# A change to a kernel

A Trainium2 kernel in Tile for eight cores. Each change is traced through the code before it is run; then its result is given, and at the end why.

## The inputs

From the reference program:

~~~python
D_MODEL = 1024
BATCH = 1
SEQ = 1024
DEPTH = 2
CTX_LEN = 256
GRID_W = 64
EPS = 1e-6
MIN_FORGET = 1e-20
D_MIX = D_MODEL
HG_HEADS = 4
HG_DIM = 64
HG_WIDTH = HG_HEADS * HG_DIM
HG_CHUNK = 64
MLA_HEADS = 6
MLA_NOPE = 64
MLA_ROPE = 32
MLA_V = 64
MLA_Q_RANK = 256
MLA_KV_RANK = 128
MLA_WIDTH = MLA_HEADS * MLA_V
NA_HEADS = 6
NA_DIM = 64
NA_WIDTH = NA_HEADS * NA_DIM
NA_WIN_R = 8
NA_WIN_C = 16
HG_IN = 5 * HG_WIDTH
MLA_IN = MLA_Q_RANK + MLA_KV_RANK + MLA_ROPE
NA_IN = 3 * NA_WIDTH
D_IN = HG_IN + MLA_IN + NA_IN
ROPE_BASE = 10000.0
Q_BLOCK = 128
N_EXPERTS = 16
EC_CAPACITY = 2
F_EXPERT = 1024
kernel_name = 'hybrid_hgrn2_mla_natten_ec_dit'
_drawn_inputs = setup_float32
def setup_float32(seed: int = 0) -> dict:
    key = jax.random.key(0)
    ks = jax.random.split(key, 22)
    def nrm(k, shape, scale):
        return jax.random.normal(k, shape, jnp.float32) * scale
    return {
        'x': nrm(ks[0], (BATCH, SEQ, D_MODEL), 1.0),
        'c': nrm(ks[1], (BATCH, D_MODEL), 1.0),
        'ctx': nrm(ks[2], (BATCH, CTX_LEN, D_MODEL), 1.0),
        'c_ctx': nrm(ks[3], (D_MODEL,), 1.0),
        'ada_w': nrm(ks[4], (DEPTH, D_MODEL, 6 * D_MODEL), 0.5 * D_MODEL ** -0.5),
        'ada_b': nrm(ks[5], (DEPTH, 6 * D_MODEL), 0.02),
        'norm_mix_g': 1.0 + nrm(ks[6], (DEPTH, D_MODEL), 0.02),
        'norm_ffn_g': 1.0 + nrm(ks[7], (DEPTH, D_MODEL), 0.02),
        'w_in': nrm(ks[8], (DEPTH, D_MODEL, D_IN), D_MODEL ** -0.5),
        'hgrn_lb_logits': nrm(ks[9], (2, DEPTH, HG_WIDTH), 0.1),
        'hgrn_onorm_g': 1.0 + nrm(ks[10], (DEPTH, HG_DIM), 0.02),
        'mla_qnorm_g': 1.0 + nrm(ks[11], (DEPTH, MLA_Q_RANK), 0.02),
        'mla_w_uq': nrm(ks[12], (DEPTH, MLA_Q_RANK, MLA_HEADS * (MLA_NOPE + MLA_ROPE)), MLA_Q_RANK ** -0.5),
        'mla_kvnorm_g': 1.0 + nrm(ks[13], (DEPTH, MLA_KV_RANK), 0.02),
        'mla_w_ukv': nrm(ks[14], (DEPTH, MLA_KV_RANK, MLA_HEADS * (MLA_NOPE + MLA_V)), MLA_KV_RANK ** -0.5),
        'na_rpb': nrm(ks[15], (DEPTH, NA_HEADS, 2 * NA_WIN_R - 1, 2 * NA_WIN_C - 1), 0.1),
        'w_out': nrm(ks[16], (DEPTH, D_MIX, D_MODEL), D_MIX ** -0.5),
        'router_w': nrm(ks[17], (DEPTH, D_MODEL, N_EXPERTS), D_MODEL ** -0.5),
        'exp_w1': nrm(ks[18], (DEPTH, N_EXPERTS, D_MODEL, F_EXPERT), D_MODEL ** -0.5),
        'exp_w3': nrm(ks[19], (DEPTH, N_EXPERTS, D_MODEL, F_EXPERT), D_MODEL ** -0.5),
        'exp_w2': nrm(ks[20], (DEPTH, N_EXPERTS, F_EXPERT, D_MODEL), F_EXPERT ** -0.5),
        'final_norm_g': 1.0 + nrm(ks[21], (D_MODEL,), 0.02),
    }
def setup_float32(seed=0):
    import zlib
    import numpy as np
    out = dict(_drawn_inputs(seed))
    spreads = {}
    factors = {'ada_b': 2.783,
     'norm_mix_g': 7.059,
     'norm_ffn_g': 5.713,
     'hgrn_lb_logits': 6.769,
     'hgrn_onorm_g': 8.0,
     'mla_qnorm_g': 8.0,
     'mla_kvnorm_g': 8.0,
     'na_rpb': 8.0,
     'final_norm_g': 2.746}
    for name, (base, spread) in spreads.items():
        noise = np.random.default_rng([zlib.crc32(name.encode()), seed]).standard_normal(out[name].shape)
        drawn = base * np.exp(spread * noise) if base else spread * noise
        out[name] = __import__('jax').numpy.asarray(drawn.astype(out[name].dtype))
    for name, factor in factors.items():
        out[name] = (out[name] * factor).astype(out[name].dtype)
    return out
def setup_inputs():
    return {k: jnp.asarray(v).astype(jnp.bfloat16) for k, v in setup_float32(0).items()}
~~~

## The kernel

This version passes the check below. Parts that the changes do not touch are left out, as marked.

~~~python
import numpy as np
import ml_dtypes
import concourse.bass as bass
from concourse import mybir
from concourse.kernels.custom_comms import mesh
BF = mybir.dt.bfloat16
F32 = mybir.dt.float32
HF_ = mybir.dt.float16
I32 = mybir.dt.int32
ALU = mybir.AluOpType
ACT = mybir.ActivationFunctionType
AX = mybir.AxisListType
GROUPS = [list(range(8))]
LEVELS = [64, 32, 16, 8, 4, 2, 1]
EPS = 1e-6
LN8 = float(np.log(8.0))
SHARD = ("core_a", "core_b", "hbm")
C_Q, C_I, C_ZF, C_ZB, C_G = 0, 256, 512, 768, 1024
C_CQ, C_CKV, C_KR = 1280, 1536, 1664
C_NQ, C_NK, C_NV = 1696, 2080, 2464
def input_shard_spec():
    return {
        "x": (None, SHARD, None),
        "ctx": (None, SHARD, None),
        "ada_w": (None, None, SHARD),
        "ada_b": (None, SHARD),
        "exp_w1": (None, SHARD, None, None),
        "exp_w3": (None, SHARD, None, None),
        "exp_w2": (None, SHARD, None, None),
    }
def _tables():
# ... lines 32 to 38 left out
    R = np.zeros((2, 128, 8, 128), np.float32)
# ... lines 40 to 99 left out
    for c in range(8):
# ... lines 101 to 109 left out
        M = np.zeros((2, 16, 16))
        N = np.zeros((2, 16))
# ... lines 112 to 133 left out
def bc(ap, axis, n):
    a = ap.unsqueeze(axis)
    shp = list(a.shape)
    shp[axis] = n
    return a.to_broadcast(shp)
def kernel(tc, ins, outs, dbg=None):
    nc = tc.nc
    V, S, G, PE, SY = nc.vector, nc.scalar, nc.gpsimd, nc.tensor, nc.sync
# ... lines 142 to 147 left out
    def dump(name, ap, layer=0, want=0):
        if dbg is not None and name in dbg and layer == want:
            SY.dma_start(out=dbg[name][tuple(slice(None) for _ in dbg[name].shape)], in_=ap)
    import contextlib
    es = contextlib.ExitStack()
    with es:
        P = es.enter_context(tc.sbuf_pool(name="persist", bufs=1))
        D = es.enter_context(tc.tile_pool(name="dram", bufs=1, space=bass.MemoryType.DRAM))
        pid = SY.partition_id()
        vpid = V.partition_id()
        rows = P.tile([128, 128], BF, name="rows")
        rowsA = P.tile([44, 128], BF, name="rowsA")
        cb = P.tile([128, cb_np.shape[1]], BF, name="cb")
        cf = P.tile([128, cf_np.shape[1]], F32, name="cf")
        pcb = P.tile([128, 640], BF, name="pcb")
        pcf = P.tile([128, pcf_np.shape[2]], F32, name="pcf")
        win = P.tile([1, 2], I32, name="win")
# ... lines 165 to 168 left out
        crow = P.tile([16, 128], BF, name="crow")
# ... lines 170 to 189 left out
        def cbv(n):
            o, w = offs[n]
            return cb[:, o:o + w]
        identb, ones, rev = cbv("ident"), cbv("ones"), cbv("rev")
        id16 = P.tile([128, 128], HF_, name="id16")
# ... lines 195 to 205 left out
        xT = P.tile([128, 8, 160], F32, name="xT")
        BIG = float(2.0 ** 64)
        mod = P.tile([128, 2, 48, 2], F32, name="mod")
        rT = P.tile([128, 84], F32, name="rT")
        lbv = P.tile([128, 2, 4], F32, name="lbv")
        gA = P.tile([128, 2, 2, 8, 2], F32, name="gA")
        W = es.enter_context(tc.sbuf_pool(name="weights", bufs=1))
        def hold(t, src):
            SY.dma_start(out=t, in_=src)
        PIECES = {"C": ((C_NK, 768), (C_CKV, 160)), "A": ((0, 1024),), "B": ((C_G, 512), (C_NQ, 384))}
        def load_win(pool, l, nm, after=None, ready=None):
            src = i_["w_in"][l].rearrange("(k p) n -> p k n", p=128)
            t = pool.tile([128, 8, 1024], BF, name="w_in" + nm, tag="ring", bufs=3)
# ... lines 219 to 231 left out
        wkr = P.tile([128, 2, 8, 96], BF, name="wkr")
        dv = lambda t: t.rearrange("p k (a b c) -> p k a b c", a=2, b=2)
        def wkr_prep(eng, WC):
            kr0 = WC[:, :, 896:928]
            eng.tensor_copy(wkr[:, 0].rearrange("p k (r c) -> p k r c", r=3), bc(kr0, 2, 3))
            for b in range(2):
                for r_ in range(3):
                    eng.tensor_copy(dv(wkr[:, 1, :, 32 * r_:32 * r_ + 32])[:, :, :, b, :], dv(kr0)[:, :, :, 1 - b, :])
        ag = dict(repeat="R p f -> S p R f")
        def exchange(moves):
            with tc.collective(replica_groups=GROUPS, shared_outs=[m[0] for m in moves], sems=len(moves)) as cc:
                incs = [cc.remote_dma_broadcast_einops(o_, i2, remote_sem=sm_, **kw) for (o_, i2, kw), sm_ in zip(moves, cc.sems)]
                for (o_, _, _), sm_, inc in zip(moves, cc.sems, incs):
                    cc.wait_inc(sm_, inc, acquire=[o_])
        def load_wsmall(l, after=None):
            uqn = W.tile([128, 2, 384], BF, name="w_uqn", tag="w_uqn")
            uqr = W.tile([128, 2, 192], BF, name="w_uqr", tag="w_uqr")
            ukk = W.tile([128, 384], BF, name="w_ukk", tag="w_ukk")
            ukv = W.tile([128, 768], BF, name="w_ukv", tag="w_ukv")
            rw = W.tile([128, 8, 16], BF, name="rw", tag="rw")
# ... lines 252 to 262 left out
        def load_wout(l, after=None):
            t = W.tile([128, 8, 1024], BF, name="w_out", tag="w_out")
            if after is not None:
                hold(t[0:1, 0:8:4, 0:8], after)
            src = i_["w_out"][l].rearrange("(k p) n -> p k n", p=128)
            for k in range(0, 8, 4):
                SY.dma_start(out=t[:, k:k + 4], in_=src[:, k:k + 4])
            return t
        def load_ada(l, after=None):
            t = W.tile([128, 8, 1024], BF, name="aw", tag="w_out")
            if after is not None:
                hold(t[0:1, 0:8:4, 0:8], after)
            src = i_["ada_w"][l].rearrange("(k p) n -> p k n", p=128)
            for k in range(0, 8, 4):
                SY.dma_start(out=t[:, k:k + 4, 0:768], in_=src[:, k:k + 4])
            return t
        def load_exp(pool, tag, which, l, e, bufs, after=None):
            t = pool.tile([128, 8, 1024], BF, name=tag, tag=tag, bufs=bufs)
            if after is not None:
                hold(t[0:1, 0:8:4, 0:8], after)
            src = i_[which][l, e].rearrange("(k p) n -> p k n", p=128)
            for k in range(0, 8, 4):
                SY.dma_start(out=t[:, k:k + 4], in_=src[:, k:k + 4])
            return t
        def norm_stat(pool, pm, T, rs=None, eng=None):
            sq = pool.tile([128, 8, 160], BF, name="sq", tag="sq")
            rs = pool.tile([128, 160], F32, name="rs", tag="rs") if rs is None else rs
# ... lines 290 to 303 left out
        rs0 = P.tile([128, 160], F32, name="rs0")
        scr = D.tile([204, 64], BF, name="scr")
        RR = tc.sbuf_pool(name="ring0", bufs=1, side="right", reuse_waits="tile")
        ring = RR.__enter__()
        sT = P.tile([128, 2, 8], HF_, name="sT")
        def mod_layer(l, aw, Q, pm):
# ... lines 310 to 313 left out
            ms = Q.tile([128, 6, 2], F32, name=f"ms{l}")
            V.tensor_tensor(ms[:], pm, bc(rT[:, 72 + 6 * l:78 + 6 * l], 2, 2), ALU.add)
            mr = Q.tile([128, 8, 12], F32, name=f"mr{l}")
# ... lines 317 to 325 left out
        with tc.sbuf_pool(name="pro", bufs=1) as Q, tc.psum_pool(name="ps0", bufs=2) as ps:
            xin = Q.tile([128, 1024], BF, name="xin")
            cin = Q.tile([32, 1024], BF, name="cin")
            SY.dma_start(out=xin[:], in_=i_["x"][0])
            aw0 = W.tile([128, 8, 1024], BF, name="aw", tag="w_out")
# ... lines 331 to 337 left out
            for half in range(2):
                px = ps.tile([128, 8, 128], BF, name="px", tag="a")
# ... lines 340 to 348 left out
            zt = Q.tile([102, 128], BF, name="zt")
            V.memset(zt[:], 0.0)
            pc_ = ps.tile([128, 16], BF, name="pc_", tag="a")
            PE.transpose(pc_[:], crow[:], identb[0:16, 0:16])
            cT = Q.tile([128, 16], F32, name="cT")
            V.tensor_copy(cT[:], pc_[:])
            pr = ps.tile([128, 128], BF, name="pr", tag="a")
# ... lines 356 to 358 left out
            sE = Q.tile([128, 16], F32, name="sE")
# ... lines 360 to 363 left out
            norm_stat(Q, ps.tile([128, 2, 512], F32, name="pn", tag="b", bufs=1), 160, rs0, V)
            pm = ps.tile([128, 6, 2], F32, name="pm", tag="a")
# ... lines 366 to 372 left out
        def norm_mod(pool, ps, hp, l, j, T):
            xn = pool.tile([128, 8, 160], F32, name="xn", tag="xn")
# ... lines 375 to 379 left out
            hT = hp.tile([128, 8, 160], HF_, name="hT", tag="hT")
            hL = hp.tile([128, 8, 160], HF_, name="hL", tag="hL")
# ... lines 382 to 399 left out
            else:
                for k in range(8):
                    V.tensor_scalar(xn[:, k, m_], xT[:, k, m_], gm[:, k], None, ALU.mult)
                rs = norm_stat(pool, ps.tile([128, 2, 512], F32, name="pn", tag="mm"), T)
# ... lines 404 to 418 left out
        def residual(xc, src, l, r0, k, T):
            V.scalar_tensor_tensor(xT[:, k, 0:128], src[:, 0:128], mod[:, l, r0 + k, 0:1], xT[:, k, 0:128], ALU.mult, ALU.add)
            if T > 128:
                S.activation(xc[:, k], src[:, 128:160], ACT.Copy, scale=mod[:, l, r0 + k, 1:2])
                if k == 7:
                    V.tensor_tensor(xT[:, :, 128:160], xT[:, :, 128:160], xc[:], ALU.add)
        for l in range(2):
            cx = l == 0
            T = 160 if cx else 128
            w_uq, w_ukv, w_r = wsm0 if l == 0 else nxt[1]
            WA, WB, WC = win_t["A"], win_t["B"], win_t["C"]
            v3 = lambda t, n: t.rearrange("p (a b) -> p a b", a=n)
            wa = PE.value_load(win[0:1, 0:1], min_val=0, max_val=3)
            with tc.sbuf_pool(name=f"mix{l}", bufs=1, reuse_waits="tile") as X, \
                    tc.sbuf_pool(name=f"mixA{l}", bufs=1, reuse_waits="tile") as A:
                mixT = X.tile([128, 8, 160], HF_, name="mixT")
                r1 = X.tile([128, 8, 1920], HF_, name="r1")
                s2 = X.tile([128, 536], HF_, name="s2")
                r2 = X.tile([128, 8, 536], HF_, name="r2")
                qna = X.tile([128, 2, 6, 160], HF_, name="qna")
                qab = X.tile([128, 6, 160], HF_, name="qab")
                qr = X.tile([128, 6, 160], HF_, name="qr")
                Qin = X.tile([128, 640], HF_, name="Qin")
                oin = X.tile([128, 2, 160], F32, name="oin")
                gsl = X.tile([128, 2, 160], F32, name="gsl")
                qd = A.tile([128, 640], HF_, name="qd")
                kb = A.tile([128, 640], HF_, name="kb")
                vh = A.tile([128, 256], HF_, name="vh")
                vblk = A.tile([128, 256], HF_, name="vblk")
                Wl = A.tile([128, 8, 640], HF_, name="Wl")
                lfp = A.tile([128, 2, 640], HF_, name="lfp")
                with tc.psum_pool(name=f"psA{l}", bufs=4, reuse_waits="tile") as ps, \
                        tc.sbuf_pool(name=f"mixN{l}", bufs=1, reuse_waits="tile") as N:
                    def mm(name="mm"):
                        return ps.tile([128, 2, 512], F32, name=name, tag="mm")
                    def mmb(name="mmb", dt=HF_):
                        return ps.tile([128, 2, 1024], dt, name=name, tag="mm")
                    w_uqn, w_uqr, w_ukk = w_uq
                    wkv = w_ukv[:].rearrange("p (h f) -> p h f", h=6)
                    s1 = N.tile([128, 1920], HF_, name="s1")
                    if l == 0:
                        wkr_prep(G, WC)
                    def prepare():
                        G.memset(qna[:, 1], 0.0)
                        G.memset(qr[96:128], 0.0)
                        G.memset(s1[96:128, 1760:1920], 0.0)
                        G.memset(vblk[:], 0.0)
                    lastN = None
                    if l == 0:
                        prepare()
                    with tc.sbuf_pool(name=f"mixN1{l}", bufs=1, reuse_waits="tile") as N1:
                        hT, hL = norm_mod(N1, ps, N, l, 0, 160)
                    if l == 1:
# ... lines 472 to 477 left out
                    def proj(out, wsl, t0, t1, both=True):
                        hs = (hT, hL) if both else (hT,)
                        for i, hx in enumerate(hs):
                            for k in range(8):
                                PE.matmul(out, lhsT=wsl(k), rhs=hx[:, k, t0:t1], start=(k == 0 and i == 0),
                                          stop=(k == 7 and i == len(hs) - 1))
                    def projt(out, t0, t1, wsl, both=True):
                        hs = (hT, hL) if both else (hT,)
                        for i, hx in enumerate(hs):
                            for k in range(8):
                                PE.matmul(out, lhsT=hx[:, k, t0:t1], rhs=wsl(k), start=(k == 0 and i == 0),
                                          stop=(k == 7 and i == len(hs) - 1))
                    def projc(out, wsl, both=True):
                        hs = (hT, hL) if both else (hT,)
                        for i, hx in enumerate(hs):
                            for k in range(8):
                                for h in range(4):
                                    PE.matmul(out[32 * h:32 * h + 32], lhsT=hx[:, k, 128:160], rhs=wsl(k, h), start=(k == 0 and i == 0),
                                              stop=(k == 7 and i == len(hs) - 1), tile_position=(0, 32 * h), skip_group_check=True)
                    if l == 0:
# ... lines 498 to 500 left out
                        dl = N2.tile([128, 4], F32, name="dl")
# ... lines 502 to 511 left out
                    sqc = N.tile([128, 160], BF, name="sqc")
# ... lines 513 to 519 left out
                    rsc = N.tile([128, 160], F32, name="rsc")
                    S.activation(rsc[:], pc[:, 1, 0:160], ACT.Ln, bias=epst, scale=1.0 / 128)
                    S.activation(rsc[:], rsc[:], ACT.Exp, scale=-0.5)
                    tk = N.tile([128, 3, 160], F32, name="tk")
# ... lines 524 to 532 left out
                    if l == 1:
                        lbf = N.tile([128, 2, 640], F32, name="lbf")
                        lbx = N.tile([128, 128], F32, name="lbx")
# ... lines 536 to 561 left out
                    e_ = N2.tile([128, 640], F32, name="e_", tag="zf", bufs=2)
                    S.activation(e_[:], zf, ACT.Exp, scale=-1.0)
                    V.tensor_scalar(e_[:], e_[:], 1e20, None, ALU.min)
                    L_ = N2.tile([128, 640], F32, name="L_", tag="zf", bufs=2)
                    S.activation(L_[:], e_[:], ACT.Ln, bias=eighth, scale=0.125)
                    sg = N2.tile([128, 640], F32, name="sg", tag="sg")
                    S.activation(sg[:], L_[:], ACT.Exp, bias=mln8, scale=-1.0)
                    kt = N2.tile([128, 640], HF_, name="kt")
# ... lines 570 to 600 left out
                    sqq = N2.tile([128, 2, 160], BF, name="sqq")
# ... lines 602 to 609 left out
                    qn = N2.tile([128, 2, 2, 160], HF_, name="qn")
# ... lines 611 to 639 left out
                    wst = N2.tile([128, 640], F32, name="wst", tag="zf", bufs=2)[:].bitcast(HF_)[:, 0:640]
                    S.activation(wst, pst[:].rearrange("p a b -> p (a b)")[:, 0:640], ACT.Exp, scale=-1.0)
                    V.tensor_tensor(wst, wst, kt[:], ALU.mult)
                    wqs = N.tile([128, 12, 32], BF, name="wqs")
# ... lines 644 to 646 left out
                    wukT = N.tile([128, 3, 128], BF, name="wukT")
# ... lines 648 to 658 left out
                    qnp = N2.tile([128, 2, 3, 160], HF_, name="qnp")
# ... lines 660 to 671 left out
                    totf = N2.tile([128, 8], F32, name="totf")
# ... lines 673 to 688 left out
                    qrt = N2.tile([128, 2, 160], HF_, name="qrt")
# ... lines 690 to 714 left out
                    inc2 = c12.remote_dma_broadcast_einops(r2[:], s2[:], remote_sem=c12.sems[1], **ag)
                    c12.wait_inc(c12.sems[0], inc1, acquire=[r1[:]])
                    if l == 0:
                        aw1 = load_ada(1, r1[0:1, 6:8, 0:8].bitcast(BF))
# ... lines 719 to 754 left out
                with tc.sbuf_pool(name=f"mixB{l}", bufs=1, side="right", reuse_waits="tile") as X:
                    def St():
                        return ps.tile([128, 1536], F32, name="St", tag="St", bufs=1)
                    def Sn():
                        return ps.tile([128, 1024], F32, name="Sn", tag="Sn", bufs=1)
                    def Tt():
                        return ps.tile([128, 1024], HF_, name="Tt", tag="Tt", bufs=2)
                    def Mt():
                        return ps.tile([128, 512], F32, name="Mt", tag="Mt", bufs=1)
# ... lines 764 to 769 left out
                    for li in range(8):
                        if li < 7:
                            s = LEVELS[li]
                            hasctx = cx and s <= 16
                            Qp = A.tile([128, 640], HF_, name="Qp", tag="Qp", bufs=3)
                            Kp = A.tile([128, 640], HF_, name="Kp", tag="Kp", bufs=3)
# ... lines 776 to 811 left out
                    smS = A.tile([128, 5, 160], HF_, name="smS")
                    s16 = A.tile([128, 32], HF_, name="s16")
# ... lines 814 to 829 left out
                    Aa = A.tile([128, 544], HF_, name="Aa")
# ... lines 831 to 840 left out
                    dump("oin", oin[:], l)
                    c12.wait_inc(c12.sems[1], inc2, acquire=[r2[:]])
                    c12_.close()
                    st = X.tile([128, 64], F32, name="st")
                    nst = [0]
                    def softmax(Sp, nq, n, norm_):
                        j = nst[0]
                        nst[0] += 3
                        mx, sm, ri = st[0:nq, j:j + 1], st[0:nq, j + 1:j + 2], st[0:nq, j + 2:j + 3]
                        with tc.issue_after(lastH.ins) if j == 0 else contextlib.nullcontext():
                            V.tensor_reduce(mx, Sp, AX.X, ALU.max, negate=True)
                        Pt = X.tile([128, 1280], HF_, name="Pt", tag="Pt", bufs=3)
                        S.activation(Pt[0:nq, 0:n], Sp, ACT.Exp, bias=mx, accum_out=sm)
                        V.reciprocal(ri, sm)
                        if norm_:
                            V.tensor_scalar(Pt[0:nq, 0:n], Pt[0:nq, 0:n], ri, None, ALU.mult)
                        return Pt, ri
                    biasT = X.tile([128, 6, 640], BF, name="biasT")
# ... lines 859 to 861 left out
                    vna = X.tile([128, 2, 384], HF_, name="vna")
                    vcc = X.tile([128, 4, 256], HF_, name="vcc")
# ... lines 864 to 876 left out
                    ckt = X.tile([128, 10, 128], HF_, name="ckt")
                    for j in range(2):
                        tv = Tt()
                        for i in range(5):
                            R = 5 * j + i
# ... lines 882 to 884 left out
                    omix = X.tile([128, 768], HF_, name="omix")
                    def mkey(o_, a_):
                        if a_ < 2:
                            return r1[:, 4 * a_:4 * a_ + 4, o_:o_ + 128]
                        return r1[:, :, o_ + 128:o_ + 160]
                    def na_scores(h):
                        Sp = Sn()
                        for i in range(2):
                            PE.matmul(Sp[:, 0:512], lhsT=qna[:, i, h, 0:128], rhs=r1[:, bass.ds(wa, 4), h * 160:h * 160 + 128], start=(i == 0), stop=False)
                        PE.matmul(Sp[:, 0:512], lhsT=rev, rhs=biasT[:, h, 0:512], start=False, stop=True)
                        for i in range(2):
                            PE.matmul(Sp[:, 512:640], lhsT=qna[:, i, h, 0:128], rhs=r1[:, bass.ds(wa + 4, 1), h * 160:h * 160 + 128], start=(i == 0), stop=False, skip_group_check=True)
                        PE.matmul(Sp[:, 512:640], lhsT=rev, rhs=biasT[:, h, 512:640], start=False, stop=True, skip_group_check=True)
                        for i in range(2):
                            PE.matmul(Sp[:, 640:896], lhsT=qna[:, i, h, 0:128], rhs=nctx(h), start=(i == 0), stop=(i == 1), skip_group_check=True)
                        Pt, ri = softmax(Sp[:, 0:896], 128, 896, False)
                        return Pt, ri
                    def na_turn(h, Pt, ri):
                        tp = Tt()
                        for i in range(7):
                            PE.transpose(tp[:, i * 128:(i + 1) * 128], Pt[:, i * 128:(i + 1) * 128], ident)
                        PT = X.tile([128, 1280], HF_, name="PT", tag="PT", bufs=2)
                        S.copy(PT[:, 0:896], tp[:, 0:896])
                        return PT, ri
                    def vwin(i, h):
                        return r1[:, bass.ds(wa + i, 1), 960 + h * 64:1024 + h * 64] if i < 5 else vna[:, i - 5, h * 64:h * 64 + 64]
                    def na_out(h, PT, ri):
                        po_ = Mt()
                        for i in range(7):
                            PE.matmul(po_[:, 0:64], lhsT=PT[:, i * 128:(i + 1) * 128], rhs=vwin(i, h),
                                      start=(i == 0), stop=(i == 6))
                        V.tensor_scalar(omix[:, 384 + h * 64:448 + h * 64], po_[:, 0:64], ri, None, ALU.mult)
                    def ml_scores(h):
                        Sp = St()
                        for a_ in range(3):
                            n_ = slice(512 * a_, 512 * a_ + (512 if a_ < 2 else 256))
                            PE.matmul(Sp[:, n_], lhsT=qab[:, h, 0:128], rhs=mkey(1440, a_), start=True, stop=False)
                            PE.matmul(Sp[:, n_], lhsT=qab[:, h, 0:128], rhs=mkey(1600, a_), start=False, stop=False)
                            PE.matmul(Sp[:, n_], lhsT=qr[:, h, 0:128], rhs=mkey(1760, a_), start=False, stop=True)
                        Pt, ri = softmax(Sp[:, 0:1280], 128, 1280, False)
                        return Pt, ri
                    def ml_turn(h, Pt, ri):
                        PT = X.tile([128, 1280], HF_, name="PT", tag="PT", bufs=2)
                        for j in range(2):
                            tp = Tt()
                            for i in range(5):
                                PE.transpose(tp[:, i * 128:(i + 1) * 128], Pt[:, (5 * j + i) * 128:(5 * j + i + 1) * 128], ident)
                            if j == 0:
                                V.tensor_copy(PT[:, 0:640], tp[:, 0:640])
                            else:
                                S.copy(PT[:, 640:1280], tp[:, 0:640])
                        return PT, ri
                    def ml_out(h, PT, ri):
                        po_ = Mt()
                        for i in range(10):
                            PE.matmul(po_[:, 0:128], lhsT=ckt[:, i, :], rhs=PT[:, i * 128:(i + 1) * 128], start=(i == 0), stop=(i == 9))
                        ol = X.tile([128, 128], HF_, name="ol", tag="ol", bufs=2)
                        V.tensor_scalar(ol[:], po_[:, 0:128], 0.0625, None, ALU.mult)
                        pu = Mt()
                        PE.matmul(pu[:, 0:64], lhsT=ol[:], rhs=wkv[:, h, 64:128], start=True, stop=True)
                        V.tensor_scalar(omix[:, h * 64:h * 64 + 64], pu[:, 0:64], ri, 16.0, ALU.mult, ALU.mult)
# ... lines 946 to 961 left out
                    def cx_turn(u_, Pt, nq):
                        tp = Tt()
                        for i in range(2):
                            PE.transpose(tp[:, i * 128:i * 128 + nq], Pt[0:nq, i * 128:(i + 1) * 128], ident[0:nq, 0:nq])
                        PT = X.tile([128, 1280], HF_, name="PT", tag="PT", bufs=2)
                        v2 = lambda t: t.rearrange("p (a b) -> p a b", a=2)[:, :, 0:nq]
                        V.tensor_copy(v2(PT[:, 0:256]), v2(tp[:, 0:256]))
                        return PT, nq
                    def cx_out(u_, PT, nq):
# ... lines 971 to 980 left out
                        else:
# ... lines 982 to 984 left out
                            ol = X.tile([128, 128], HF_, name="ol", tag="ol", bufs=2)
# ... lines 986 to 993 left out
                    tsum = X.tile([128, 8, 8], F32, name="tsum")
                    tt_ = X.tile([128, 4, 16], F32, name="tt_")
                    Lg = X.tile([128, 16, 4], F32, name="Lg")
                    tmp = X.tile([128, 16, 16], F32, name="tmpL")
                    Wt = X.tile([128, 16, 4], HF_, name="Wt")
                    r2v = r2[:, :, 0:512].rearrange("p r (s e) -> p r s e", e=64)
                    if cx:
                        Lc = X.tile([128, 8, 4], F32, name="Lc")
                        Wc = X.tile([128, 8, 4], HF_, name="Wc")
                        Sc = X.tile([128, 8, 4, 64], HF_, name="Sc")
# ... lines 1004 to 1042 left out
                    def hg_norm():
                        sqo = X.tile([128, 2, 160], BF, name="sqo")
                        S.activation(sqo[:, :, 0:T], oin[:, :, 0:T], ACT.Square)
                        pr2 = Mt()
                        for g in range(2):
                            PE.matmul(pr2[:, g * 160:g * 160 + T], lhsT=blk, rhs=sqo[:, g, 0:T], start=True, stop=True)
                        ro = X.tile([128, 2, 160], F32, name="ro")
                        S.activation(ro[:, :, 0:T], v3(pr2[:, 0:320], 2)[:, :, 0:T], ACT.Ln, bias=epst, scale=1.0 / 64)
                        S.activation(ro[:, :, 0:T], ro[:, :, 0:T], ACT.Exp, scale=-0.5)
                        V.tensor_tensor(ro[:, :, 0:T], ro[:, :, 0:T], gsl[:, :, 0:T], ALU.mult)
                        V.scalar_tensor_tensor(mixT[:, 0:2, 0:T], oin[:, :, 0:T], rT[:, 70 + l:71 + l], ro[:, :, 0:T], ALU.mult, ALU.mult)
                    def mix_turn(b):
                        tp = Tt()
                        for i in range(2):
                            o_ = 384 * i + 128 * b
                            PE.transpose(tp[:, i * 128:(i + 1) * 128], omix[:, o_:o_ + 128], ident)
                        S.copy(mixT[:, 2 + b:8:3, 0:128], v3(tp[:, 0:256], 2))
# ... lines 1060 to 1071 left out
                    def mod1():
                        mod_layer(1, aw1, P, Mt()[:, 0:12].rearrange("p (a b) -> p a b", a=6))
                        wo.append(load_wout(0))
# ... lines 1075 to 1093 left out
                    xc = X.tile([128, 8, 32], F32, name="xc") if cx else None
                    psB.__exit__(None, None, None)
                    with tc.psum_pool(name=f"psC{l}", bufs=8, reuse_waits="tile") as ps:
                        for d_ in range(8):
                            pw = ps.tile([128, 512], F32, name="pw", tag="pw")
# ... lines 1099 to 1102 left out
            RR = tc.sbuf_pool(name=f"ring{l + 1}", bufs=1, side="right", reuse_waits="tile")
# ... lines 1104 to 1106 left out
            with tc.sbuf_pool(name=f"moe{l}", bufs=1, reuse_waits="tile") as X, \
                    tc.psum_pool(name=f"psD{l}", bufs=4, reuse_waits="tile") as ps:
                def mm(name="mm"):
                    return ps.tile([128, 2, 512], F32, name=name, tag="mm")
                def mmb(name="mmb", dt=HF_):
                    return ps.tile([128, 2, 1024], dt, name=name, tag="mm")
# ... lines 1113 to 1115 left out
                XT = [X.tile([128, 8, 160], HF_, name=f"XT{e}") for e in range(2)]
                gate = [X.tile([128, 2], F32, name=f"gate{e}") for e in range(2)]
                ohT = X.tile([128, 8, 2, 128], BF, name="ohT")
                ohr = X.tile([128, 8, 256], BF, name="ohr")
                y = [X.tile([128, 1024], HF_, name=f"y{e}") for e in range(2)]
                yc = [X.tile([128, 1024], HF_, name=f"yc{e}") for e in range(2)] if cx else None
                ohcT = X.tile([128, 2, 256], BF, name="ohcT") if cx else None
                with tc.sbuf_pool(name=f"moeE{l}", bufs=1, reuse_waits="tile") as E:
# ... lines 1124 to 1134 left out
                    aff = E.tile([128, 2, 16], F32, name="aff")
                    if not cx:
                        V.memset(aff[:], 0.0)
                    sa = E.tile([128, 3, 2], F32, name="sa")
# ... lines 1139 to 1144 left out
                    ar = E.tile([128, 8, 32], F32, name="ar")
# ... lines 1146 to 1151 left out
                    HF = 1280 if cx else 1024
                    htk = E.tile([128, 1280], HF_, name="htk")
# ... lines 1154 to 1157 left out
                    hal = X.tile([128, 10240], HF_, name="hal", tag="A20")
# ... lines 1159 to 1161 left out
                    incs = [cc.remote_dma_broadcast_einops(o_, i2, remote_sem=sm_, **ag)
                            for o_, i2, sm_ in ((ar[:], aff[:].rearrange("p a b -> p (a b)"), cc.sems[0]), (hal, htk[:, 0:HF], cc.sems[1]))]
                    cc.wait_inc(cc.sems[0], incs[0], acquire=[ar[:]])
                    arf = ar[:]
                    al = E.tile([128, 8, 2], F32, name="al")
                    V.tensor_scalar(al[:], arf[:, :, bass.ds(vpid * 2, 2)], 2.0 ** -126, None, ALU.max)
                    bcv = [E.tile([128, 1024], F32, name=f"bcv{e}") for e in range(2)]
                    oh = [E.tile([128, 1024], BF, name=f"oh{e}") for e in range(2)]
                    als = E.tile([128, 8, 2], F32, name="als")
                    V.tensor_scalar(als[:], al[:], -BIG, None, ALU.mult)
                    acc = E.tile([128, 2, 8], F32, name="acc")
                    rk = E.tile([128, 2, 8], F32, name="rk")
                    a3 = E.tile([128, 2, 8, 3], BF, name="a3")
                    def keep_warm(dst, n, src=None):
                        for _ in range(n):
                            PE.matmul(dst, lhsT=ones, rhs=cb[:, 0:512] if src is None else src, start=True, stop=True, skip_group_check=True)
                    def bcast(e):
                        for j in (1, 0):
                            pb_ = mm()
                            for R in range(4 * j, 4 * j + 4):
                                PE.transpose(pb_[:, 0, (R % 4) * 128:(R % 4) * 128 + 128], al[:, R, e:e + 1].to_broadcast([128, 128]), identf)
                            with tc.issue_after(sqi[0].ins) if e else contextlib.nullcontext():
                                S.copy(bcv[e][:, 512 * j:512 * j + 512], pb_[:, 0, :])
                    sqi = []
                    def rank(e, first_=None):
                        cmps = []
                        eqd = E.tile([128, 8, 160], BF, name="eqd", tag="sq")[:, :, 0:128]
                        for n_, R in enumerate((4, 5, 6, 7, 0, 1, 2, 3)):
# ... lines 1190 to 1193 left out
                            cmp = E.tile([128, 1024 - 128 * R], BF, name="cmp", tag=f"cmp{R}", bufs=1)
                            sc_ = al[:, R, e:e + 1]
                            with tc.issue_after(first_) if e else contextlib.nullcontext():
                                V.tensor_scalar(cmp[:], bcv[e][:, 128 * R:], sc_, 0.0, ALU.is_gt, ALU.add, accum_out=acc[:, e, R:R + 1])
                            cmps.append(cmp)
                        G.tensor_tensor(eqd, eqd, bc(Rsm[1], 1, 8), ALU.mult)
                        def finish():
                            pcf_ = mm()
                            pcs = pcf_[:, 0, 0:8]
                            for n_, (R, cmp) in enumerate(zip((4, 5, 6, 7, 0, 1, 2, 3), cmps)):
                                for Q in range(R + 1, 8):
                                    PE.matmul(pcs[:, Q:Q + 1], lhsT=cmp[:, (Q - R) * 128:(Q - R) * 128 + 128], rhs=ones[:, 0:1],
# ... lines 1206 to 1212 left out
                            rkb = E.tile([128, 8], BF, name="rkb", tag="rkb", bufs=2)
# ... lines 1214 to 1218 left out
                    def dispatch(e):
                        for dp in range(4):
                            pd = mm()
                            for i in range(2):
                                d_ = 2 * dp + i
                                for R in range(8):
                                    PE.matmul(pd[:, i, 0:128], lhsT=hal[:, R, d_ * 128:(d_ + 1) * 128], rhs=oh[e][:, R * 128:(R + 1) * 128],
                                              start=(R == 0), stop=(R == 7))
                            eng = S.copy if e == 0 or dp % 2 else V.tensor_copy
                            eng(XT[e][:, 2 * dp:2 * dp + 2, 0:128], pd[:, :, 0:128])
                    def slots(e):
                        po2 = mmb(dt=BF)
                        for R in range(8):
                            PE.transpose(po2[:, 0, R * 128:(R + 1) * 128], oh[e][:, R * 128:(R + 1) * 128], identb)
                        S.copy(ohT[:, :, e, :], po2[:, 0, :].rearrange("p (r t) -> p r t", r=8))
                        pg_ = mm()[:, 0, 0:3]
                        for R in range(8):
                            PE.matmul(pg_, lhsT=oh[e][:, R * 128:(R + 1) * 128], rhs=a3[:, e, R, :], start=(R == 0), stop=(R == 7))
                        V.tensor_reduce(gate[e][:, 0:1], pg_, AX.X, ALU.add)
                    if cx:
                        alr = E.tile([128, 8, 2], F32, name="alr")
                        V.tensor_copy(alr[96:128], arf[96:128, :, bass.ds(vpid * 2 + 16, 2)])
                        bcc = E.tile([128, 2, 256], F32, name="bcc")
# ... lines 1242 to 1247 left out
                    if cx:
                        alc = E.tile([128, 2, 2], F32, name="alc")
# ... lines 1250 to 1252 left out
                        for e in range(2):
                            for j in range(2):
                                cc2 = E.tile([128, 2, 256], BF, name="cc2", tag="cc2", bufs=2)
# ... lines 1256 to 1260 left out
                        ohc = X.tile([128, 8, 2, 32], BF, name="ohc")
                        po2 = mmb(dt=BF)
                        oc4 = E.tile([128, 8, 160], F32, name="oc4", tag="xn")[:].rearrange("p a b -> p (a b)").bitcast(BF)[0:32, 0:2048]
# ... lines 1264 to 1273 left out
                    if not cx:
                        bcast(1)
                    cc.wait_inc(cc.sems[1], incs[1], acquire=[hal])
                    cc_.close()
                    ew[(0, 2)] = load_exp(ring, "ring", "exp_w2", l, 0, 3, hal[0:1, 6:8, 0:8].bitcast(BF))
# ... lines 1279 to 1296 left out
                    a4 = E.tile([128, 2, 8], F32, name="a4")
# ... lines 1298 to 1302 left out
                    if cx:
                        for e in range(2):
                            gj = E.tile([128, 256], BF, name="gj", tag="gj")
                            V.scalar_tensor_tensor(gj[:], ohcT[:, e, :], 4.0, bcc[:, e, :], ALU.mult, ALU.mult, accum_out=gate[e][:, 1:2])
                    def up(e, mid=None):
                        Ht = X.tile([128, 8, 160], HF_, name="Ht", tag="Ht", bufs=2)
                        for f0 in range(0, 8, 3):
# ... lines 1310 to 1316 left out
                            sl = X.tile([128, 3, 160], HF_, name="sl", tag="sl", bufs=2)
# ... lines 1318 to 1330 left out
                    slots(1)
                    mesh.tile_mesh_alltoall_device(tc, ohr[:], ohT[:].rearrange("p r e t -> p r (e t)"), replica_groups=GROUPS)
                    dump("XT", XT[0][:], l)
                    if l == 1:
                        xtok = X.tile([128, 2, 512], F32, name="xtok")
                        grow = X.tile([128, 2, 512], F32, name="grow")
                        fgrow = X.tile([128, 2, 512], F32, name="fgrow")
# ... lines 1338 to 1343 left out
                with tc.sbuf_pool(name=f"moeL{l}", bufs=1, reuse_waits="tile") as L:
                    yr0 = X.tile([128, 10240], HF_, name="yr0", tag="A20")[:, 0:8192].rearrange("p (r f) -> p r f", r=8)
                    yr1 = L.tile([128, 2, 8, 512], HF_, name="yr1")
                    if cx:
                        sbc = L.tile([128, 8, 8, 32], HF_, name="sbc")
                        rbc = L.tile([128, 8, 256], HF_, name="rbc")
                    def down(e, j, parts=1):
                        n = 512 // parts
                        for q in range(parts):
                            c0 = j * 512 + q * n
                            py = mm()[:, 0, 0:n]
                            for f in range(8):
                                PE.matmul(py, lhsT=Ht[:, f, 0:128], rhs=ew[(e, 2)][:, f, c0:c0 + n], start=(f == 0), stop=(f == 7))
                            yj = y[e][:, c0:c0 + n]
                            if cx:
                                S.activation(yj, py, ACT.Copy, scale=gate[e][:, 0:1])
                            else:
                                V.scalar_tensor_tensor(yj, py, gate[e][:, 0:1], grow[:, j, c0 - j * 512:c0 - j * 512 + n], ALU.mult, ALU.mult)
                    ycl = [None]
                    def down_ctx(e):
                        pyc = mm()
                        for hf in range(2):
                            for j in range(2):
                                for g in range(4):
                                    f = 4 * hf + g
                                    PE.matmul(pyc[32 * g:32 * g + 32, j, :], lhsT=Ht[:, f, 128:160], rhs=ew[(e, 2)][:, f, j * 512:(j + 1) * 512],
                                              start=(hf == 0), stop=(hf == 1), tile_position=(0, 32 * g), skip_group_check=True)
                        ycl[0] = V.tensor_scalar(yc[e][:], pyc[:].rearrange("p a b -> p (a b)"), gate[e][:, 1:2], None, ALU.mult)
                    ew[(1, 1)] = load_exp(ring, "ring", "exp_w3", l, 1, 3)
# ... lines 1373 to 1392 left out
                    if l == 0:
                        with tc.issue_after(ycl[0].ins):
                            wkr_prep(V, win_t["C"])
                    moves = [(yr0, y[0][:], ag)]
                    if cx:
                        moves.append((yr1[:, 0], y[1][:, 0:512], ag))
                    else:
                        moves += [(yr1[:, 0, :, c:c + 256], y[1][:, c:c + 256], ag) for c in (0, 256)]
                    if cx:
                        moves.append((rbc[:], sbc[:].rearrange("p s d t -> p s (d t)"), dict(rearrange="R P S F -> S P R F")))
                    moves.append((yr1[:, 1], y[1][:, 512:1024], ag))
                    exchange(moves)
                    tc.keep_in_program_order(S.preload_act_table_set("natural_log_exp_and_others"))
# ... lines 1406 to 1408 left out
                    pfs = [mm() for _ in range(2)]
                    pf = lambda hf: pfs[hf][:, 0, :]
                    def combine(e, hf):
                        for R in range(0 if cx else 8):
                            rhs = yr1[:, hf, R] if e else yr0[:, R, hf * 512:hf * 512 + 512]
                            PE.matmul(pf(hf), lhsT=ohr[:, R, e * 128:e * 128 + 128], rhs=rhs, start=(e == 0 and R == 0), stop=(e == 1 and R == 7))
                        for i in range(4 if cx else 0):
                            for R in range(8):
                                lw = yr1[:, hf, R, i * 128:i * 128 + 128] if e else yr0[:, R, hf * 512 + i * 128:hf * 512 + i * 128 + 128]
                                PE.matmul(pf(hf)[:, i * 128:i * 128 + 128], lhsT=lw, rhs=ohr[:, R, e * 128:e * 128 + 128],
                                          start=(e == 0 and R == 0 and i == 0), stop=(e == 1 and R == 7), skip_group_check=True)
                    combine(0, 0)
                    if cx:
                        combine(0, 1)
                        xc = L.tile([128, 8, 32], F32, name="xc")
                        for hf in range(2):
                            combine(1, hf)
                            for d_ in range(4 * hf, 4 * hf + 4):
                                residual(None, pf(hf)[:, (d_ % 4) * 128:(d_ % 4) * 128 + 128], l, 40, d_, 128)
                            if hf == 0:
                                pfc = mm()
                                for R in range(8):
# ... lines 1431 to 1434 left out
                    if l == 1:
                        ss = L.tile([128, 4], F32, name="ss")
                        om = L.tile([128, 2, 512], BF, name="om")
                        sq2 = L.tile([128, 2, 512], BF, name="sq2")
                        rsr = L.tile([128, 8], F32, name="rsr")
                        oa = X.tile([128, 10240], BF, name="oa", tag="A20")
                        oav = [oa[:, hf * 4096:(hf + 1) * 4096].rearrange("p (r f) -> p r f", r=8) for hf in range(2)]
                        ob = [L.tile([128, 8, 512], BF, name=f"ob{hf}") for hf in range(2)]
                        with tc.collective(replica_groups=GROUPS, shared_outs=[oav[0], oav[1], rsr[:]], sems=3) as cc:
                            incs = []
                            for hf in range(2):
                                if hf == 1:
                                    combine(0, 1)
                                combine(1, hf)
                                V.tensor_tensor(xtok[:, hf], xtok[:, hf], pf(hf), ALU.add)
                                V.tensor_tensor(om[:, hf], xtok[:, hf], fgrow[:, hf], ALU.mult)
                                if hf == 0:
                                    incs.append(cc.remote_dma_broadcast_einops(oav[0], om[:, 0], remote_sem=cc.sems[0], **ag))
                                S.activation(sq2[:, hf], xtok[:, hf], ACT.Square, accum_out=ss[:, hf:hf + 1])
                                if hf == 0:
                                    V.tensor_scalar(ss[:, 2:3], ss[:, 0:1], 1.0 / 1024, EPS, ALU.mult, ALU.add)
                            S.activation(ss[:, 3:4], ss[:, 1:2], ACT.Ln, bias=ss[:, 2:3], scale=1.0 / 1024)
                            S.activation(ss[:, 3:4], ss[:, 3:4], ACT.Exp, scale=-0.5)
                            incr = cc.remote_dma_broadcast_einops(rsr[:].unsqueeze(2), ss[:, 3:4], remote_sem=cc.sems[2], **ag)
                            incs.append(cc.remote_dma_broadcast_einops(oav[1], om[:, 1], remote_sem=cc.sems[1], **ag))
                            incs.append(incr)
                            for i_2, dst in ((0, oav[0]), (2, rsr[:]), (1, oav[1])):
                                cc.wait_inc(cc.sems[i_2], incs[i_2], acquire=[dst])
                        for hf in range(2):
                            for R in range(8):
                                if R % 4 == 3:
                                    S.activation(ob[hf][:, R], oav[hf][:, R], ACT.Copy, scale=rsr[:, R:R + 1])
                                else:
                                    V.tensor_scalar(ob[hf][:, R], oav[hf][:, R], rsr[:, R:R + 1], None, ALU.mult)
                                if R == 3 or R == 7:
                                    rows_ = slice(R - 3, R + 1)
                                    (SY, S)[R // 4 if hf else 0].dma_start(out=outs[0][0].rearrange("(r p) f -> p r f", p=128)[:, rows_, hf * 512:(hf + 1) * 512], in_=ob[hf][:, rows_])
            if l == 1:
                RR.__exit__(None, None, None)
~~~

## The check

Each version is built for the chip and then run in the instruction-level simulator with its race detector on. The run must end, and the outputs must be finite and agree with the reference within bounds. A version can fail by a data race, a semaphore race, a deadlock, NaN or inf, wrong values, a read of memory that it has not written, or a refusal by the build. The simulator fills memory that was never written with NaN and refuses most reads of bytes that still belong to an earlier tile. Tile gives a tile its slot at its first write; tiles of one tag take their slots in the order in which the code first writes them, while other ready work may be reordered; a deadlock over slots is found when the kernel is built.

## Change 1, to the kernel above

~~~diff
--- before.py
+++ after.py
@@ -1401,7 +1401,18 @@
                     if cx:
                         moves.append((rbc[:], sbc[:].rearrange("p s d t -> p s (d t)"), dict(rearrange="R P S F -> S P R F")))
                     moves.append((yr1[:, 1], y[1][:, 512:1024], ag))
-                    exchange(moves)
+                    last_ = contextlib.ExitStack()
+                    if cx:
+                        exchange(moves)
+                    else:
+                        rsr = L.tile([128, 8], F32, name="rsr")
+                        oa = X.tile([128, 10240], BF, name="oa", tag="A20")
+                        oav = [oa[:, hf * 4096:(hf + 1) * 4096].rearrange("p (r f) -> p r f", r=8) for hf in range(2)]
+                        cc = last_.enter_context(tc.collective(replica_groups=GROUPS, shared_outs=[m[0] for m in moves] + [oav[0], oav[1], rsr[:]], sems=len(moves) + 3))
+                        sems_ = cc.sems[len(moves):]
+                        incm = [cc.remote_dma_broadcast_einops(o_, i2, remote_sem=sm_, **kw) for (o_, i2, kw), sm_ in zip(moves, cc.sems)]
+                        for (o_, _, _), sm_, inc in list(zip(moves, cc.sems, incm))[:-1]:
+                            cc.wait_inc(sm_, inc, acquire=[o_])
                     tc.keep_in_program_order(S.preload_act_table_set("natural_log_exp_and_others"))
                     if l == 0:
                         for nm in "AB":
@@ -1436,11 +1447,8 @@
                         ss = L.tile([128, 4], F32, name="ss")
                         om = L.tile([128, 2, 512], BF, name="om")
                         sq2 = L.tile([128, 2, 512], BF, name="sq2")
-                        rsr = L.tile([128, 8], F32, name="rsr")
-                        oa = X.tile([128, 10240], BF, name="oa", tag="A20")
-                        oav = [oa[:, hf * 4096:(hf + 1) * 4096].rearrange("p (r f) -> p r f", r=8) for hf in range(2)]
                         ob = [L.tile([128, 8, 512], BF, name=f"ob{hf}") for hf in range(2)]
-                        with tc.collective(replica_groups=GROUPS, shared_outs=[oav[0], oav[1], rsr[:]], sems=3) as cc:
+                        with last_:
                             incs = []
                             for hf in range(2):
                                 if hf == 1:
@@ -1449,17 +1457,18 @@
                                 V.tensor_tensor(xtok[:, hf], xtok[:, hf], pf(hf), ALU.add)
                                 V.tensor_tensor(om[:, hf], xtok[:, hf], fgrow[:, hf], ALU.mult)
                                 if hf == 0:
-                                    incs.append(cc.remote_dma_broadcast_einops(oav[0], om[:, 0], remote_sem=cc.sems[0], **ag))
+                                    incs.append(cc.remote_dma_broadcast_einops(oav[0], om[:, 0], remote_sem=sems_[0], **ag))
+                                    cc.wait_inc(cc.sems[len(moves) - 1], incm[-1], acquire=[moves[-1][0]])
                                 S.activation(sq2[:, hf], xtok[:, hf], ACT.Square, accum_out=ss[:, hf:hf + 1])
                                 if hf == 0:
                                     V.tensor_scalar(ss[:, 2:3], ss[:, 0:1], 1.0 / 1024, EPS, ALU.mult, ALU.add)
                             S.activation(ss[:, 3:4], ss[:, 1:2], ACT.Ln, bias=ss[:, 2:3], scale=1.0 / 1024)
                             S.activation(ss[:, 3:4], ss[:, 3:4], ACT.Exp, scale=-0.5)
-                            incr = cc.remote_dma_broadcast_einops(rsr[:].unsqueeze(2), ss[:, 3:4], remote_sem=cc.sems[2], **ag)
-                            incs.append(cc.remote_dma_broadcast_einops(oav[1], om[:, 1], remote_sem=cc.sems[1], **ag))
+                            incr = cc.remote_dma_broadcast_einops(rsr[:].unsqueeze(2), ss[:, 3:4], remote_sem=sems_[2], **ag)
+                            incs.append(cc.remote_dma_broadcast_einops(oav[1], om[:, 1], remote_sem=sems_[1], **ag))
                             incs.append(incr)
                             for i_2, dst in ((0, oav[0]), (2, rsr[:]), (1, oav[1])):
-                                cc.wait_inc(cc.sems[i_2], incs[i_2], acquire=[dst])
+                                cc.wait_inc(sems_[i_2], incs[i_2], acquire=[dst])
                         for hf in range(2):
                             for R in range(8):
                                 if R % 4 == 3:
~~~

### Trace

1. The diff, hunk by hunk.
 - Hunk 1: `exchange(moves)` stays for `cx`. For l = 1, `rsr` (pool L), `oa` (pool X, tag "A20") and the `oav` views are made before the exchange. One `tc.collective` is opened on `last_` with `shared_outs=[m[0] for m in moves] + [oav[0], oav[1], rsr[:]]` and `sems=len(moves) + 3`. All moves are sent, and all but the last are waited for.
 - Hunk 2: the later creation of `rsr`, `oa` and `oav` goes, and `with tc.collective(... sems=3)` becomes `with last_:`.
 - Hunk 3: the final sends and waits use `sems_[0..2]`. The wait for the last move comes after the `oav[0]` send at hf = 0.

2. Semaphore counts. For l = 1, `cx` is false, so moves are `yr0`, `yr1[:, 0, :, 0:256]`, `yr1[:, 0, :, 256:512]` and `yr1[:, 1]`: four. `sems=7`. Moves use sems 0 to 3, and `sems_` is sems 4, 5 and 6. Sends: `oav[0]` on 4, `oav[1]` on 5, `rsr` on 6. Waits: 0, 1, 2 early, 3 at hf = 0, then 4, 6, 5 through `i_2` = 0, 2, 1. Each semaphore carries one send and one wait, so no wait can be met by another send's increments.

3. Does the deferred wait still precede its readers? `yr1[:, 1]` is read as `yr1[:, hf, R]` with e = 1 and hf = 1, in `combine(1, 1)`. The wait `cc.wait_inc(cc.sems[len(moves) - 1], incm[-1], acquire=[moves[-1][0]])` is traced in the hf = 0 trip. `combine(0, 0)` and `combine(0, 1)` read `yr0`, waited on sem 0; `combine(1, 0)` reads `yr1[:, 0]`, waited on sems 1 and 2. Every reader follows its wait.

4. Names and the l = 0 path. At l = 0 `last_` is an empty stack, and `exchange(moves)` is unchanged. `with last_:` sits under `if l == 1`, so `cc`, `sems_` and `incm` exist there. `rsr` is 8 fp32, 32 bytes a partition, and moves only within L. `oa` has the size of `hal`, 10240 two-byte elements, so tag "A20" stays at 20480 bytes a partition. No growth.

5. Slots of tag "A20". Pool X is `tc.sbuf_pool(name=f"moe{l}", bufs=1, ...)`, and no A20 tile gives its own `bufs`: one slot. Its tenants in layer 1 are `hal`, then `yr0` (`X.tile([128, 10240], HF_, name="yr0", tag="A20")[:, 0:8192]`), then `oa`. `yr0` occupies bytes 0 to 16383 of the slot, and `oav[0]` and `oav[1]` occupy bytes 0 to 8191 and 8192 to 16383. The two tiles are therefore the same bytes.

6. What did the old code need? `oa` may take the slot only once `yr0` is released, which is after all of its accessors. The readers are `combine(0, 0)` and `combine(0, 1)`. The latter was traced inside the old collective: `if hf == 1: combine(0, 1)`, after the `oav[0]` send. Question: did the old code deadlock on that? `combine(0, 1)` depends only on `yr0`, `ohr` and its PSUM tile. It needs nothing from the second collective, so it can be scheduled while the opening of that collective waits for the slot. The send of `oav[0]` must not reach a peer whose `yr0` columns 512 to 1023 are still being read, so the landing buffer must be announced as free before a peer writes it. Under the old code that announcement could be held until `combine(0, 1)` was done. The order is feasible because the data of `yr0` came from an earlier collective, already complete.

7. The same, with one collective. `yr0` and `oav` are now both in one `shared_outs` list, and the collective is opened before the `yr0` send. Run it:
 - `hal` is released after `dispatch` and its other readers; `yr0` can then take the slot.
 - The opening also hands out `oav[0]` and `oav[1]`, whose tile `oa` needs the same single slot. It must wait for the release of `yr0`.
 - The release of `yr0` waits for all its accessors, among them the landing of the sem 0 send and `combine(0, 0)` and `combine(0, 1)`.
 - These wait for `cc.wait_inc(cc.sems[0], ...)`, which waits for the peers' `yr0` sends.
 - The peers' `yr0` sends belong to the same collective and come after its opening, which has not happened because `oa` has no slot.
 The ring is opening, `oa` slot, `yr0` release, `combine`, `yr0` arrival, opening. All eight cores run the same code, so no peer breaks it.

8. Question: could the ring be broken by giving each output its own readiness, so that only the `oav` sends wait for `oa`? Then `yr0` would be announced alone, its sends would go, `combine` would run, and `oa` would be announced later. The printed lines give one list to one opening, and nothing in the call pairs an output with a send or a semaphore. The builder's inside is not visible here, so this escape remains possible but unsupported. It would have to be a per-output handshake ordered after a release caused by the collective's own traffic.

9. Question: could `oa` instead take its slot only at `wait_inc(..., acquire=[dst])`, with no waiting at the opening? Then peers' `oav[0]` data, sent after their `combine(1, 0)`, could land in bytes that this core still reads in `combine(0, 1)`: `yr0[:, R, 512:1024]` for R = 0 to 3 lies in the first 8192 bytes. The old order had the same overlap and passed, so the opening has to take part in the slot hand-over. This reading is the weaker one.

10. Remaining places. The `om` and `sq2` tiles keep their order and are written before their sends. `S.activation(sq2...)` reads `xtok` after the vector add. `rsr` is written only by the sem 6 arrival and read after its wait. `ob` is read after the waits on sems 4, 6 and 5. The removed block took no wait with it except the collective opening of step 6, and that opening was the point at which `oa` could follow `yr0`. PSUM use is the same: `pfs` holds two `mm` tiles. The Trainium skill does not say how a collective's outputs are announced.

11. Weighing. Semaphores, names, space and reader order close. The remaining fault is the sharing of one A20 slot by two outputs of one collective, of which the later can be placed only after the earlier has been received and consumed. That ring does not depend on timing, and slot cycles are found at build time, before any run. A race on the same bytes is the runner-up if the opening does not wait. The forecast is a deadlock over slots at build.

Verdict before the run: it deadlocks (chance of passing: 12 in 100).

### Result

The version deadlocked.

~~~text
concourse.bass_interp.DeadlockException: Deadlock detected!
Tile oa_6047 (needed by I-6048, InstRemoteDMABroadcastHostgenTriggerAnt from kernel.py::1411) is waiting for a slot of tag 'A20' of pool 'moe1' (bufs=1); all of that tag's slots are held by yr0_5847.
If the tiles on a line above must be live at the same time, raise bufs= for their tag or give some of them another tag.
Core 0, ins I-6050, InstRemoteDMABroadcastHostgenTriggerAnt from kernel.py::1413 deadlocked waiting for instruction I-6048, InstRemoteDMABroadcastHostgenTriggerAnt from kernel.py::1411 to complete in instruction I-6050
Core 0, ins I-6051, InstRemoteDMABroadcastHostgenTriggerAnt from kernel.py::1413 deadlocked waiting for instruction I-6048, InstRemoteDMABroadcastHostgenTriggerAnt from kernel.py::1411 to complete in instruction I-6051
Core 0, ins I-6051, InstRemoteDMABroadcastHostgenTriggerAnt from kernel.py::1413 deadlocked waiting for instruction I-6050, InstRemoteDMABroadcastHostgenTriggerAnt from kernel.py::1413 to start in instruction I-6051
Core 0, ins I-6052, InstRemoteDMABroadcastHostgenTriggerAnt from kernel.py::1413 deadlocked waiting for instruction I-6051, InstRemoteDMABroadcastHostgenTriggerAnt from kernel.py::1413 to start in instruction I-6052
Core 0, ins I-6054, InstRemoteWaitInc from kernel.py::1415 deadlocked waiting for instruction I-6050, InstRemoteDMABroadcastHostgenTriggerAnt from kernel.py::1413 to complete i
~~~

## Trying a fix

Step 7 found it: `oa_6047` cannot take the single `A20` slot of `moe1` from `yr0_5847`, so opening I-6048 holds sends I-6050 and I-6051. The early landing area must lie elsewhere; `ob`, first written after `yr0` is consumed, can use `A20` instead. The message is cut.

~~~diff
--- before.py
+++ after.py
@@ -1407,5 +1407,5 @@
                     else:
                         rsr = L.tile([128, 8], F32, name="rsr")
-                        oa = X.tile([128, 10240], BF, name="oa", tag="A20")
+                        oa = L.tile([128, 8192], BF, name="oa")
                         oav = [oa[:, hf * 4096:(hf + 1) * 4096].rearrange("p (r f) -> p r f", r=8) for hf in range(2)]
                         cc = last_.enter_context(tc.collective(replica_groups=GROUPS, shared_outs=[m[0] for m in moves] + [oav[0], oav[1], rsr[:]], sems=len(moves) + 3))
@@ -1448,5 +1448,6 @@
                         om = L.tile([128, 2, 512], BF, name="om")
                         sq2 = L.tile([128, 2, 512], BF, name="sq2")
-                        ob = [L.tile([128, 8, 512], BF, name=f"ob{hf}") for hf in range(2)]
+                        ob_ = X.tile([128, 10240], BF, name="ob", tag="A20")
+                        ob = [ob_[:, hf * 4096:(hf + 1) * 4096].rearrange("p (r f) -> p r f", r=8) for hf in range(2)]
                         with last_:
                             incs = []
~~~

The opening no longer needs the slot that `yr0` holds, and early `oav` arrivals touch no byte that `combine(0, 1)` reads. Pool L gains 16384 bytes for `oa` and loses 16384 for the two `ob` tiles; `A20` stays at 20480. `ob` waits only for consumed `yr0` data. The remaining risks are the seven semaphores of one collective and its longer open span, neither contradicted by a printed line. Chance of passing: 82 in 100.

The patched version passed the check.

The run confirms that, in the simulator (no chip was used), the merged collective builds and passes with `oa` outside `A20`; it tested the two edits together. The patch cures the fault. "`ob` waits only for consumed `yr0` data" holds for its slot alone: its writes read `oav` and `rsr` and wait for those arrivals too. They need this core's own second half, so `yr0` is consumed before them in any case. No other printed place needs mending.

## Why change 1 failed

A tile's release depends on all its accessors, so an output of a collective must not need a slot whose holder is filled by sends that stand behind that collective's opening.

In the original kernel `oa` and `yr0` shared the slot too, but `exchange(moves)` was a separate, earlier collective, so the `yr0` sends stood behind nothing that needed `oa`.

On a chip. The build stops while the instructions are being ordered, so no program exists and nothing reaches a chip.

The trace in hindsight. Step 7 decided it. The printed message shows the opening waiting for the slot and the sends waiting for the opening; the links through `combine` come from the code.

Step 10 has a false detail. It says that `om` and `sq2` are written before their sends, but `sq2` is never sent: the sends there take `om[:, 0]`, `om[:, 1]` and `ss[:, 3:4]`. The verdict does not rest on it.

The result settles the doubt of step 8: whatever readiness each output has, the first sends wait for a signal that needs `oa`. It also settles step 9: `oa` is needed at the opening, not at `wait_inc`. Both steps rested on a guess about the builder and were marked so. The race that step 9 weighed is absent from the patched version, where `oa` shares no tag with `yr0`.

To carry over. When two collectives are merged, check for each entry of `shared_outs` which tile must be released before it has a slot, whether or not that tile is an output too: if that release waits for sends that stand behind the same opening, the build deadlocks.
